# A change to a kernel

A Trainium2 kernel in Tile for eight cores. Each change is traced through the code before it is run; then its result is given, and at the end why.

## The inputs

From the reference program:

~~~python
D_MODEL = 1024
BATCH = 1
SEQ = 1024
DEPTH = 1
D_PLE = 256
RWKV_WIDTH = D_MODEL // 2
HEAD_SIZE = 64
N_HEADS = RWKV_WIDTH // HEAD_SIZE
POOL_WIDTH = D_MODEL - RWKV_WIDTH
POOL_WINDOWS = (2, 4, 8, 16)
N_POOL_GROUPS = len(POOL_WINDOWS)
POOL_GROUP = POOL_WIDTH // N_POOL_GROUPS
DECAY_LORA = 64
AAA_LORA = 64
GATE_LORA = 128
RWKV_SPLITS = (RWKV_WIDTH, 2 * RWKV_WIDTH, 3 * RWKV_WIDTH, 3 * RWKV_WIDTH + DECAY_LORA, 3 * RWKV_WIDTH + DECAY_LORA + AAA_LORA)
RWKV_IN = 3 * RWKV_WIDTH + DECAY_LORA + AAA_LORA + GATE_LORA
IN_WIDTH = RWKV_IN + POOL_WIDTH
D_FF = -(-8 * D_MODEL // (3 * 256)) * 256
ALPHA = (2.0 * DEPTH) ** 0.25
BETA = (8.0 * DEPTH) ** -0.25
LN_EPS = 1e-5
GN_EPS = 1e-5 * HEAD_SIZE
kernel_name = 'hybrid_rwkv7_pool_deepnorm'
~~~

The reference program's inputs, by name, type and shape, before any split over the cores:

~~~text
x: bfloat16 [1, 1024, 1024]
p: bfloat16 [1, 1, 1024, 256]
ln_in_g: bfloat16 [1024]
ln_in_b: bfloat16 [1024]
w_in: bfloat16 [1, 1024, 2304]
mu_shift: bfloat16 [1, 1792]
w0: bfloat16 [1, 512]
wl_up: bfloat16 [1, 64, 512]
a0: bfloat16 [1, 512]
al_up: bfloat16 [1, 64, 512]
gl_up: bfloat16 [1, 128, 512]
k_k: bfloat16 [1, 512]
k_a: bfloat16 [1, 512]
r_k: bfloat16 [1, 8, 64]
lnx_g: bfloat16 [1, 512]
lnx_b: bfloat16 [1, 512]
pool_w: bfloat16 [1, 4, 128, 128]
pool_scale: bfloat16 [1, 512]
w_out: bfloat16 [1, 1024, 1024]
ln1_g: bfloat16 [1, 1024]
ln1_b: bfloat16 [1, 1024]
ffn_gate: bfloat16 [1, 1024, 2816]
ffn_up: bfloat16 [1, 1024, 2816]
ffn_down: bfloat16 [1, 2816, 1024]
pl_proj: bfloat16 [1, 256, 1024]
pl_gate: bfloat16 [1, 1024, 1024]
ln2_g: bfloat16 [1, 1024]
ln2_b: bfloat16 [1, 1024]
~~~

## The kernel

This version passes the check below. Parts that the changes do not touch are left out, as marked.

~~~python
import ml_dtypes
import numpy as np
import concourse.bass as bass
from concourse import mybir
from concourse.kernels.custom_comms.mesh import tile_mesh_alltoall_device
from concourse.libnrt import PhysicalAddress, get_dma_mask_from_physical, logical_to_physical_core_id
from contextlib import ExitStack
AF = mybir.ActivationFunctionType
OP = mybir.AluOpType
BF = mybir.dt.bfloat16
F32 = mybir.dt.float32
ALL = ("core_a", "core_b", "hbm")
GROUPS = [list(range(8))]
CDEC = float(np.exp(-0.5))
ALPHA = float(2.0 ** 0.25)
LN_EPS = 1e-5
GN_EPS = 1e-5 * 64
NFF = 22
LEVELS = (2, 4, 8, 16, 32)
WIDE = ("ident", "rst", "up_s", "up_i", "cen", "ones")
HALF = ("id64", "us64", "u1", "l2", "l4", "l8", "l16", "l32")
KO = (0, 4, 1, 5, 2, 6, 3, 7)
# ... lines 23 to 43 left out
    def upper(b):
        return ((s // (2 * b)) == (t // (2 * b))) & ((t // b) % 2 == 1) & ((s // b) % 2 == 0)
# ... lines 46 to 71 left out
def kernel(tc, ins, outs):
    nc = tc.nc
    out = outs[0]
    V, A, G, PE, SP = nc.vector, nc.scalar, nc.gpsimd, nc.tensor, nc.sync
# ... lines 76 to 79 left out
    NT = tab.shape[1]
# ... lines 81 to 84 left out
    def cm(h, j):
        return (j // 2) * 4 + h * 2 + (j % 2)
    with ExitStack() as top:
# ... lines 88 to 92 left out
        masks = cp.tile([128, NT], BF, name="masks")
        wz = cp.tile([128, 512], BF, name="wz")
        V.memset(wz[:], 0.5)
        def warm(n, t):
            for _ in range(n):
                PE.matmul(t, lhsT=wz[:, 0:128], rhs=wz[:, 0:t.shape[-1]], start=True, stop=True)
        def mk(n):
            if n in WIDE:
                o = WIDE.index(n) * 128
                return masks[:, o:o + 128]
            o = len(WIDE) * 128 + HALF.index(n) * 64
            return masks[:, o:o + 64]
        ident = mk("ident")
        A.preload_act_table_set("natural_log_exp_and_others")
        xo = f1.tile([128, 1024], BF, name="xo")
        SP.dma_start(out=xo[:, 0:512], in_=ins["x"][0, :, 0:512])
        A.dma_start(out=xo[:, 512:1024], in_=ins["x"][0, :, 512:1024])
        vrA = f1.tile([18, 128], BF, name="vrA")
# ... lines 111 to 115 left out
        wsl = f1.tile([128, 8, 448], BF, name="wsl")
# ... lines 117 to 121 left out
        mub = f1.tile([128, 1, 64], BF, name="mub")
        for i_, o_ in ((0, 512),):
            SP.dma_start(out=mub[:, i_, :], in_=ins["mu_shift"][0:1, bass.ds(pid * 64 + o_, 64)].to_broadcast([128, 64]))
        wsh = f1.tile([128, 1, 8, 64], BF, name="wsh")
        vrB = f1.tile([10, 128], BF, name="vrB")
        vrC = fa.tile([20, 128], BF, name="vrC")
        def dup(r, n):
            return vrB[r:r + n, :].rearrange("j (h c) -> j h c", h=2)
        wal = cp.tile([128, 64], BF, name="wal")
# ... lines 131 to 142 left out
        glt = cp.tile([128, 64], BF, name="glt")
        lgx = cp.tile([128, 64], BF, name="lgx")
        lbx = cp.tile([128, 64], BF, name="lbx")
        bandt = cp.tile([128, 4, 128], BF, name="bandt")
        edget = cp.tile([128, 2, 4, 16], BF, name="edget")
        vecA = cp.tile([128, 18], F32, name="vecA")
        derl = cp.tile([128, 2], F32, name="derl")
        vec = cp.tile([128, 30], F32, name="vec")
        der = cp.tile([128, 16], F32, name="der")
        ybT = cp.tile([128, 4, 128], BF, name="ybT")
        ycat = cp.tile([128, 8, 64], BF, name="ycat")
        ysend = cp.tile([128, 8, 64], BF, name="ysend")
        pin = cp.tile([128, 256], BF, name="pin")
        plp = cp.tile([128, 2, 1024], BF, name="plp")
        hTo = cp.tile([128, 8, 130], BF, name="hTo")
        G.memset(hTo[:, :, 0:2], 0.0)
        hTa = cp.tile([128, 8, 128], BF, name="hTa")
        zs = cp.tile([128, 3, 2, 256], BF, name="zs")
        lgg = cp.tile([128, 8, 64], BF, name="lgg")
        bvg = cp.tile([128, 8, 64], BF, name="bvg")
        epsg = cp.tile([128, 1], F32, name="epsg")
        V.memset(epsg[:], GN_EPS)
        epsl = cp.tile([128, 1], F32, name="epsl")
        V.memset(epsl[:], LN_EPS)
        ln15 = cp.tile([128, 1], F32, name="ln15")
        V.memset(ln15[:], 15.0 * float(np.log(2.0)))
        rst = fa.tile([128, 4, 128], BF, name="rst")
        G.tensor_copy(out=rst[:], in_=mk("rst").unsqueeze(1).to_broadcast([128, 4, 128]))
        def ln_stats(halves, pool, tagp):
            st = pool.tile([128, 2, 6], F32, name=tagp + "st")
            mv = pool.tile([128, 2], F32, name=tagp + "mv")
            rs = pool.tile([128, 1], F32, name=tagp + "rs")
            nb = pool.tile([128, 1], F32, name=tagp + "nb")
            for q in range(2):
                V.bn_stats(out=st[:, q, :], in_=halves[q])
            V.bn_aggr(out=mv[:], in_=st[:])
            A.activation(rs[:], mv[:, 1:2], AF.Ln, bias=epsl[:])
            A.activation(rs[:], rs[:], AF.Exp, scale=-0.5)
            V.scalar_tensor_tensor(out=nb[:], in0=mv[:, 0:1], scalar=-1.0, in1=rs[:], op0=OP.mult, op1=OP.mult)
            return rs, nb
# ... lines 183 to 197 left out
        hTe = [f1.tile([128, 8, 4, 130], BF, name="hTe%d" % i) for i in range(2)]
        lsend = f1.tile([128, 2, 130], BF, name="lsend")
        lg = fa.tile([128, 8, 2, 130], BF, name="lg")
        pm = top.enter_context(tc.psum_pool(name="pm", bufs=1))
        def bank(shape, dt=F32, nm="b"):
            return pm.tile(shape, dt, name=nm, tag="ps", bufs=6)
        def bank2(shape, dt=F32, nm="c"):
            return pm.tile(shape, dt, name=nm, tag="psq", bufs=2)
        UN = {"k": (256, 8), "r": (320, 7), "v": (384, 9)}
        zp = {n: bank([128, 2, 256], F32, "z" + n) for n in UN}
        ACTE, PEE, DVEE = mybir.EngineType.Activation, mybir.EngineType.PE, mybir.EngineType.DVE
        zwarm = zp["v"][:].rearrange("p a b -> p (a b)")
        with tc.manual_schedule(engines={ACTE, PEE, DVEE}):
# ... lines 211 to 215 left out
            xh = f1.tile([128, 1024], BF, name="xh")
# ... lines 217 to 225 left out
            t1l = f1.tile([128, 2, 128], F32, name="t1l")
# ... lines 227 to 237 left out
            def vrows(r_, n_, o_):
                vps = bank2([128, 32], BF, "vps2")
                PE.transpose(vps[:, 0:n_], r_[:], ident[0:n_, 0:n_])
                V.tensor_copy(out=vec[:, o_:o_ + n_], in_=vps[:, 0:n_])
# ... lines 242 to 248 left out
        PLE = mybir.EngineType.Pool
# ... lines 250 to 261 left out
        wout = wp.tile([128, 8, 1024], BF, name="wout", offset=0)
        gate = [wp.tile([128, 8, 1408], BF, name="gate%d" % i, offset=16384 + i * 22528) for i in range(2)]
        up = [wp.tile([128, 8, 1408], BF, name="up0", offset=16384 + 45056)]
        wu = wp.tile([128, 8, 512], BF, name="wu", offset=16384 + 67584)
        seed = hTe[1][0:1, 0, 0, 2:3]
        G.tensor_copy(out=wu[0:1, 0, 0:1], in_=seed)
        hTl = cp.tile([128, 8, 32], BF, name="hTl")
# ... lines 269 to 271 left out
        poolw = cp.tile([128, 4, 128], BF, name="poolw")
# ... lines 273 to 282 left out
        def halo(piece):
            V.tensor_copy(out=hTe[piece][:, 1:8, :, 1], in_=hTe[piece][:, 0:7, :, 129])
        def zmm(n, piece, which=(0, 1), ks=range(4)):
            col = UN[n][0]
            taps = 2 if n == "k" else 1
            for tap in which[:taps]:
                for k in ks:
                    kk_ = piece * 4 + k
                    lt = wsl[:, kk_, col:col + 64] if tap == 0 else wsh[:, 0, kk_, :]
                    for q in range(2):
                        for h in range(2):
                            c0 = q * 4 + h * 2
                            PE.matmul(zp[n][64 * h:64 * h + 64, q, :], lhsT=lt, rhs=hTe[piece][:, c0:c0 + 2, k, 2 - tap:130 - tap], start=(piece == 0 and tap == 0 and k == 0 and q == 0), stop=(piece == 1 and tap == taps - 1 and k == 3 and q == 1))
        E32 = ("thw", "cs", "nrm", "csm")
        def ta(shape, dt, nm):
            if nm in ("sq", "rn", "rk"):
                return fa.tile(shape, dt, name=nm, tag="e16", bufs=2)
            if nm in E32:
                return fa.tile(shape, dt, name=nm, tag="e32", bufs=4)
            return fa.tile(shape, dt, name=nm)
# ... lines 303 to 330 left out
        def c4(t):
            return t[:].rearrange("p (a b) -> p a b", a=4)
        t1s = {}
        t2s = {}
        def shift_a(n):
            vi = UN[n][1]
            ps = zp[n]
            t1s[n] = t1 = fa.tile([128, 2, 256], F32, name="t1", tag="t1", bufs=1)
            t2s[n] = t_ = fa.tile([128, 2, 256], BF, name="t2", tag="t2", bufs=1)
            G.memset(t_[0:64, 0, 0:1], 0.0)
            A.activation(t1[:], ps[:], AF.Identity, scale=der[:, vi:vi + 1])
        def shift_b(n):
            vi = UN[n][1]
            ps, t_ = zp[n], t2s[n]
            A.activation(t_[:, :, 1:256], ps[:, :, 0:255], AF.Identity, scale=vec[:, vi:vi + 1])
            A.activation(t_[64:128, :, 0], ps[0:64, :, 255], AF.Identity, scale=vec[0:64, vi:vi + 1])
            A.activation(t_[0:64, 1, 0:1], ps[64:128, 0, 255:256], AF.Identity, scale=vec[64:128, vi:vi + 1])
        def shift_g(n):
            u = list(UN).index(n)
            G.tensor_tensor(out=zs[:, u], in0=t1s[n][:], in1=t2s[n][:], op=OP.add)
        R2 = (slice(0, 64), slice(64, 128))
        def half(n, k):
            return mk(n).unsqueeze(1).to_broadcast([128, k, 64])
        LTd = ta([128, 8, 64], BF, "LTd")
        LTo = ta([64, 8, 64], BF, "LTo")
        U = fa.tile([128, 8, 64], BF, name="U", tag="U", bufs=2)
        M = fa.tile([128, 8, 64], BF, name="M", tag="M", bufs=2)
        bks = {}
        def bscores(jp):
            bks[jp] = bk = [bank([128, 2, 128]) for _ in range(2)]
            for m in range(2):
                for h in range(2):
                    j = jp * 2 + m
                    hs = R2[h]
                    PE.matmul(bk[h][0:64, m, 0:128], lhsT=bn[hs, j, 0:64], rhs=aq[hs, j, 0, :], start=True, stop=True)
                    PE.matmul(bk[h][64:128, m, 0:64], lhsT=bn[hs, j, 64:128], rhs=aq[hs, j, 0, 64:128], start=True, stop=True)
        def bevac(jp):
            gs = slice(jp * 4, jp * 4 + 4)
            for h in range(2):
                c0 = cm(h, jp * 2)
                V.tensor_tensor(out=LTd[:, c0:c0 + 2, :], in0=bks[jp][h][:, :, 0:64], in1=half("us64", 2), op=OP.mult)
            V.tensor_tensor(out=LTd[:, gs, :], in0=LTd[:, gs, :], in1=half("id64", 4), op=OP.add)
            V.tensor_tensor(out=U[:, gs, :], in0=LTd[:, gs, :], in1=half("u1", 4), op=OP.mult)
            ps = bank2([128, 4, 64])
            for i in range(4):
                for r in R2:
                    PE.matmul(ps[r, i, :], lhsT=U[r, jp * 4 + i, :], rhs=mk("id64")[r, :], start=True, stop=True)
            A.copy(M[:, gs, :], ps[:])
        uT = cp.tile([128, 2, 512], BF, name="uT")
        ups = {}
        def umm(ks):
            if 0 in ks:
                ups[0] = bank2([128, 512], F32, "ups")
            for k in ks:
                PE.matmul(ups[0][:], lhsT=hTo[:, k, 2:130], rhs=wu[:, k, :], start=(k == 0), stop=(k == 7))
        def uhalo():
            ups[1] = bank([128, 512], F32, "uph")
            for a in range(2):
                for j in range(4):
                    PE.matmul(ups[1][32 * j:32 * j + 32, :], lhsT=hTl[:, 2 * j + a, :], rhs=wu[:, 2 * j + a, :], start=(a == 0), stop=(a == 1), tile_position=(0, 32 * j))
        with tc.manual_schedule(engines={ACTE, PEE, DVEE}):
# ... lines 392 to 422 left out
            kz = zp["k"][:].rearrange("p a b -> p (a b)")
            A.activation(kk[:], kz, AF.Identity, scale=vec[:, 4:5])
            V.tensor_tensor(out=sq[:], in0=kk[:], in1=kk[:], op=OP.mult)
            V.tensor_tensor(out=k2[:], in0=k2[:], in1=kz, op=OP.mult)
            psn = bank2([128, 512], F32, "psn")
            PE.matmul(psn[:], lhsT=mk("ones"), rhs=sq[:], start=True, stop=True)
            zmm("v", 0, ks=(2, 3))
            zmm("v", 1)
            for i in range(2):
                G.tensor_copy(out=hTl[:, i * 4:i * 4 + 4, :], in_=hTe[i][:, bass.ds(prev, 1), :, 98:130].rearrange("p r k t -> p (r k) t"))
            G.tensor_scalar(out=sgd[:], in0=sgd[:], scalar1=0.5, scalar2=0.5, op0=OP.mult, op1=OP.add)
            A.activation(eqx[:, :, 0], cs[:, :, 63], AF.Exp, scale=CDEC)
            A.activation(ek[:], csm[:], AF.Exp, scale=CDEC)
            A.activation(eqx[:, :, 1:129], csm[:], AF.Exp, scale=-CDEC)
            shift_a("r")
            QS = (slice(0, 256), slice(256, 512))
            for qs in QS:
                V.tensor_scalar(out=nrm[:, qs], in0=psn[:, qs], scalar1=1e-24, scalar2=None, op0=OP.max)
            for qs in QS:
                A.activation(nrm[:, qs], nrm[:, qs], AF.Ln, scale=float(2.0 ** 30))
                A.activation(rn[:, qs], nrm[:, qs], AF.Exp, bias=ln15[:], scale=-0.5)
            V.tensor_tensor(out=c4(ane), in0=c4(ane), in1=ek[:], op=OP.mult)
            for q in range(2):
                qs = QS[q]
                js = slice(q * 2, q * 2 + 2)
                V.tensor_tensor(out=kkn[:, qs], in0=kk[:, qs], in1=rn[:, qs], op=OP.mult)
                V.tensor_tensor(out=aq[:, js, 0, :], in0=c4(kkn)[:, js], in1=eqx[:, js, 0:128], op=OP.mult)
                V.tensor_tensor(out=bn[:, js], in0=c4(kkn)[:, js], in1=c4(ane)[:, js], op=OP.mult)
            A.activation(f64[:], e64[:], AF.Exp, scale=-CDEC)
            bscores(0)
            umm(range(2))
            bscores(1)
            for h in range(2):
                A.copy(ff[64 * h:64 * h + 64, :].rearrange("p (q m) -> p q m", q=2), f64[:].rearrange("p (q h m) -> p q h m", q=2, h=2)[:, :, h, :])
            umm(range(2, 4))
            shift_b("r")
            bevac(0)
            umm(range(4, 6))
            bevac(1)
            for jp in range(2):
                for h in range(2):
                    c0 = cm(h, jp * 2)
                    A.copy(LTo[:, c0:c0 + 2, :], bks[jp][h][0:64, :, 64:128])
        shift_g("r")
        G.tensor_tensor(out=aq[:, :, 1, :], in0=rz.rearrange("p (a b) -> p a b", a=4), in1=eqx[:, :, 1:129], op=OP.mult)
        G.tensor_tensor(out=kt[:], in0=c4(k2), in1=ek[:], op=OP.mult)
        bc = {}
        def bc_load(nm, pool, **kw):
            t = pool.tile([128, 1024], BF, name="bc_" + nm, **kw)
            if nm.startswith("ln1"):
                G.tensor_copy(out=t[0:1, 0:1], in_=ycat[0:1, 0, 0:1])
            SP.dma_start(out=t[:], in_=ins[nm][0].unsqueeze(0).to_broadcast([128, 1024]))
            bc[nm] = t
        gv = ins["ffn_gate"][0].rearrange("(k p) c -> p k c", p=128)
        uv = ins["ffn_up"][0].rearrange("(k p) c -> p k c", p=128)
        def w_load(wt, src, q):
            SP.dma_start(out=wt[q // 2][:, :, (q % 2) * 704:(q % 2) * 704 + 704], in_=src[:, :, q * 704:q * 704 + 704])
        def w_part(wt, src, lo, hi):
            SP.dma_start(out=wt[1][:, :, lo:hi], in_=src[:, :, 1408 + lo:1408 + hi])
        SP.dma_start(out=poolw[:], in_=ins["pool_w"][0].rearrange("g c d -> c g d"))
        SP.dma_start(out=wout[:], in_=ins["w_out"][0].rearrange("(k p) c -> p k c", p=128))
        SP.dma_start(out=glt[:], in_=ins["gl_up"][0])
        SP.dma_start(out=lgx[:], in_=ins["lnx_g"][0:1, :].to_broadcast([128, 64]))
        SP.dma_start(out=lbx[:], in_=ins["lnx_b"][0:1, :].to_broadcast([128, 64]))
        SP.dma_start(out=bandt[:].rearrange("p g t -> p (g t)"), in_=band_d[:, :])
        SP.dma_start(out=edget[:].rearrange("p a g t -> p (a g t)"), in_=edge_d[bass.ds(pid * 128, 128), :])
        w_load(gate, gv, 0)
        w_load(up, uv, 0)
        w_load(gate, gv, 1)
        w_load(up, uv, 1)
        SP.dma_start(out=pin[:], in_=ins["p"][0, 0])
        SP.dma_start(out=plp[:], in_=ins["pl_proj"][0].rearrange("(k p) c -> p k c", p=128))
        w_part(gate, gv, 0, 640)
        f1s.close()
        f2 = fbs.enter_context(tc.sbuf_pool(name="frontb", bufs=1, reuse_waits="tile"))
        def t2(shape, dt, nm):
            return f2.tile(shape, dt, name=nm)
        QbT = t2([128, 8, 128], BF, "QbT")
        AkT = t2([128, 8, 128], BF, "AkT")
        QkT = t2([128, 8, 128], BF, "QkT")
        U6 = t2([128, 8, 128], BF, "U6")
        vtok = t2([128, 8, 64], BF, "vtok")
        vcen = t2([128, 8, 64], BF, "vcen")
        ktok = t2([128, 8, 64], BF, "ktok")
        btok = t2([128, 8, 64], BF, "btok")
        ga = t2([128, 8, 2, 64], BF, "ga")
        gtok = t2([128, 8, 64], BF, "gtok")
        bon = t2([128, 8], F32, "bon")
        ones = t2([128, 1], BF, "ones")
        kh = ta([128, 4, 128], BF, "kh")
        bh = ta([128, 4, 128], BF, "bh")
        up_s = mk("up_s").unsqueeze(1)
        up_i = mk("up_i").unsqueeze(1)
        G.memset(U6[64:128, :, 0:64], 0.0)
        G.memset(ones[:], 1.0)
        dF = fa.tile([64, 8, 64], F32, name="dF", tag="e32", bufs=4)
        G.tensor_tensor(out=dF[:], in0=ident[0:64, 0:64].unsqueeze(1).to_broadcast([64, 8, 64]), in1=f64[:].unsqueeze(2).to_broadcast([64, 8, 64]), op=OP.mult)
        def level(M, U, b, f1_, f2_, f3_, fpe):
            last = b == 32
            X = fa.tile([128, 8, 64], BF, name="X", tag="X", bufs=2)
            M2 = fa.tile([128, 8, 64], BF, name="M2", tag="M", bufs=2)
            U2 = U6 if last else fa.tile([128, 8, 64], BF, name="U2", tag="U", bufs=2)
            for g in range(2):
                gs = slice(g * 4, g * 4 + 4)
                ps = bank([128, 4, 64])
                for i in range(4):
                    for r in R2:
                        PE.matmul(ps[r, i, :], lhsT=LTd[r, g * 4 + i, :], rhs=M[r, g * 4 + i, :], start=True, stop=True)
                V.tensor_tensor(out=X[:, gs, :], in0=ps[:], in1=half("l%d" % b, 4), op=OP.mult)
            fpe()
            f1_()
            pss = [bank([128, 4, 64]) for _ in range(2)]
            if b > 2:
                warm(1 if b == 4 else 2, pss[0][:].rearrange("p a b -> p (a b)"))
            for g in range(2):
                for i in range(4):
                    for r in R2[:1] if last else R2:
                        PE.matmul(pss[g][r, i, :], lhsT=U[r, g * 4 + i, :], rhs=X[r, g * 4 + i, :], start=True, stop=True)
            rows = R2[0] if last else slice(0, 128)
            A.copy(M2[rows, 0:4, :], pss[0][rows])
            f2_[0]()
            V.tensor_copy(out=M2[rows, 4:8, :], in_=pss[1][rows])
            f2_[1]()
            for g in range(2):
                gs = slice(g * 4, g * 4 + 4)
                ps = bank([128, 4, 64])
                for i in range(4):
                    for r in R2:
                        PE.matmul(ps[r, i, :], lhsT=X[r, g * 4 + i, :], rhs=U[r, g * 4 + i, :], start=True, stop=True)
                if last:
                    for r in R2:
                        A.copy(U2[r, gs, r], ps[r])
                else:
                    A.copy(U2[:, gs, :], ps[:])
            f3_()
            return M2, U2
        def none():
            pass
        kb = {}
        def kscores(jp, h):
            kb[jp, h] = bk = bank2([128, 2, 256])
            for m in range(2):
                j = jp * 2 + m
                PE.matmul(bk[:, m, :], lhsT=kt[R2[h], j, :], rhs=aq[R2[h], j, :, :].rearrange("p a b -> p (a b)"), start=True, stop=True)
        def amask(jp, h):
            c0 = cm(h, jp * 2)
            V.tensor_tensor(out=AkT[:, c0:c0 + 2, :], in0=kb[jp, h][:, :, 0:128], in1=up_s.to_broadcast([128, 2, 128]), op=OP.mult)
        def qmask(jp, h):
            c0 = cm(h, jp * 2)
            A.copy(QkT[:, c0:c0 + 2, :], kb[jp, h][:, :, 128:256])
            G.tensor_tensor(out=QkT[:, c0:c0 + 2, :], in0=QkT[:, c0:c0 + 2, :], in1=up_i.to_broadcast([128, 2, 128]), op=OP.mult)
        qb = {}
        def qscores(jp, h):
            qb[jp, h] = bk = bank2([128, 2, 128])
            for m in range(2):
                j = jp * 2 + m
                PE.matmul(bk[:, m, :], lhsT=bn[R2[h], j, :], rhs=aq[R2[h], j, 1, :], start=True, stop=True)
        def bmask(jp, h):
            c0 = cm(h, jp * 2)
            V.tensor_tensor(out=QbT[:, c0:c0 + 2, :], in0=qb[jp, h][:], in1=up_i.to_broadcast([128, 2, 128]), op=OP.mult)
        def totok(src, dst, cen=False, late=False):
            ps = bank([128, 4, 128], F32 if cen else BF, "tk")
            for j in range(4):
                if cen:
                    PE.matmul(ps[:, j, :], lhsT=src[:, j, :], rhs=mk("cen"), start=True, stop=True)
                else:
                    PE.transpose(ps[:, j, :], src[:, j, :], ident)
            def evac(q, cpy=A.copy):
                cpy(dst[:, q * 4:q * 4 + 4, :].rearrange("p (h m) c -> p m h c", h=2), ps[:, 2 * q:2 * q + 2, :].rearrange("p m (h c) -> p m h c", h=2))
            if late:
                return lambda q: evac(q, lambda o, i: V.tensor_copy(out=o, in_=i))
            evac(0)
            evac(1)
        vz4 = vz.rearrange("p (a b) -> p a b", a=4)
        def gatep():
            psg = bank([128, 8, 64])
            for c in range(8):
                PE.matmul(psg[:, c, :], lhsT=sgd[:, c, :], rhs=glt[:], start=True, stop=True)
            A.copy(gtok[:], psg[:])
        def bonus():
            for h in range(2):
                psb = bank([128, 8])
                for j in range(4):
                    c = cm(h, j)
                    PE.matmul(psb[:, c:c + 1], lhsT=rk[R2[h], j * 128:(j + 1) * 128], rhs=ones[R2[h], :], start=True, stop=True)
                A.copy(bon[:].rearrange("p (q h m) -> p q h m", q=2, h=2)[:, :, h], psb[:].rearrange("p (q h m) -> p q h m", q=2, h=2)[:, :, h])
        order.enter_context(tc.manual_schedule(engines={ACTE, PEE, DVEE}))
        if True:
            def vshift():
                shift_b("v")
                shift_g("v")
            M, U = level(M, U, 2, none, (none, none), lambda: (umm(range(6, 8)), uhalo(), shift_a("v"), A.copy(uT[:, 0, :], ups[0][:])), lambda: (vrows(vrC, 20, 10), totok(aq[:, :, 0, :], ga[:, :, 1, :])))
            G.tensor_copy(out=bandt[:, :, 0:16], in_=edget[:, 0])
            for j in range(4):
                G.tensor_scalar(out=bh[:, j, :], in0=bn[:, j, :], scalar1=ff[:, j:j + 1], scalar2=None, op0=OP.mult)
            M, U = level(M, U, 4, none, (lambda: amask(0, 0), none), lambda: (qmask(0, 0), vshift()), lambda: (kscores(0, 0)))
            for j in range(4):
                G.tensor_scalar(out=kh[:, j, :], in0=kt[:, j, :], scalar1=ff[:, j:j + 1], scalar2=None, op0=OP.mult)
            G.tensor_scalar(out=rk[:], in0=rz, scalar1=vec[:, 6:7], scalar2=None, op0=OP.mult)
            G.tensor_tensor(out=rk[:], in0=rk[:], in1=k2[:], op=OP.mult)
            M, U = level(M, U, 8, none, (lambda: amask(0, 1), lambda: bmask(0, 0)), lambda: (qmask(0, 1), gatep()), lambda: (kscores(0, 1), qscores(0, 0)))
            M, U = level(M, U, 16, none, (lambda: amask(1, 0), lambda: bmask(0, 1)), lambda: (qmask(1, 0), totok(vz4, vcen[:], True)), lambda: (kscores(1, 0), qscores(0, 1)))
            M, U = level(M, U, 32, none, (lambda: amask(1, 1), lambda: bmask(1, 0)), lambda: qmask(1, 1), lambda: (kscores(1, 1), qscores(1, 0)))
            dT = t2([128, 4, 128], BF, "dT")
            def pool_band():
                psd = bank([128, 4, 128], F32, "psd")
                for g in range(4):
                    PE.matmul(psd[:, g, :], lhsT=uT[:, 0, g * 128:g * 128 + 128], rhs=bandt[:, g, :], start=(g == 0), stop=False)
                for g in range(4):
                    PE.matmul(psd[:, g, 0:16], lhsT=uT[:, 1, g * 128:g * 128 + 128], rhs=edget[:, 1, g, :], start=False, stop=(g == 3))
                return psd
            def hmix(n):
                mix.append(bank([128, 512], F32, "mixp"))
                for k in range(4 * n, 4 * n + 4):
                    PE.matmul(mix[n][:, (k % 4) * 128:(k % 4) * 128 + 128], lhsT=hTa[:, k, :], rhs=ident, start=(k % 4 == 0), stop=False)
            mix = []
            X = fa.tile([128, 8, 64], BF, name="X6", tag="X", bufs=2)
            ps = bank([128, 8, 64])
            warm(2, ps[:].rearrange("p a b -> p (a b)"))
            for c in range(8):
                PE.matmul(ps[64:128, c, :], lhsT=LTo[:, c, :], rhs=M[0:64, c, :], start=True, stop=True)
            psA = bank([128, 8, 64])
            for c in range(8):
                PE.matmul(psA[:, c, :], lhsT=AkT[:, c, :], rhs=vcen[:, c, :], start=True, stop=True)
            V.tensor_copy(out=X[64:128, 0:4, :], in_=ps[64:128, 0:4, :])
            A.copy(X[64:128, 4:8, :], ps[64:128, 4:8, :])
            totok(bh[:], btok[:])
            vev = totok(vz4, vtok[:], late=True)
            ps = bank([128, 8, 64])
            warm(1, ps[:].rearrange("p a b -> p (a b)"))
            for c in range(8):
                PE.matmul(ps[0:64, c, :], lhsT=X[64:128, c, :], rhs=U[64:128, c, 64:128], start=True, stop=True)
            V.tensor_copy(out=ga[:, 0:4, 0, :], in_=psA[:, 0:4, :])
            A.copy(ga[:, 4:8, 0, :], psA[:, 4:8, :])
            vev(0)
            V.tensor_copy(out=U[0:64, 0:4, 64:128], in_=ps[0:64, 0:4, :])
            A.copy(U[0:64, 4:8, 64:128], ps[0:64, 4:8, :])
            qscores(1, 1)
            bonus()
            totok(kh[:], ktok[:])
            hmix(0)
            bmask(1, 1)
            vev(1)
            V.tensor_copy(out=uT[:, 1, :], in_=ups[1][:])
            ua = t2([128, 8, 2, 64], BF, "ua")
            for g in range(2):
                ps = bank([128, 4, 128])
                for i in range(4):
                    c = g * 4 + i
                    PE.matmul(ps[:, i, :], lhsT=U[:, c, :], rhs=ga[:, c].rearrange("p a b -> p (a b)"), start=True, stop=True)
                (V.tensor_copy if g == 0 else A.copy)(ua[:, g * 4:g * 4 + 4].rearrange("p c a b -> p c (a b)"), ps[:])
            PT = t2([64, 8, 64], BF, "PT")
            def pmap(g):
                gs = slice(g * 4, g * 4 + 4)
                psp = bank([64, 4, 64])
                for c in range(g * 4, g * 4 + 4):
                    PE.matmul(psp[:, c - g * 4, :], lhsT=ua[:, c, 1, :], rhs=btok[:, c, :], start=True, stop=True)
                V.tensor_tensor(out=PT[:, gs], in0=psp[:], in1=dF[:, gs], op=OP.add)
            QhT = t2([64, 8, 128], BF, "QhT")
            def qhat(cs_):
                ps = bank([64, 4, 128], F32, "qh")
                for i, c in enumerate(cs_):
                    h, j = (c % 4) // 2, (c // 4) * 2 + c % 2
                    PE.matmul(ps[:, i, :], lhsT=ua[:, c, 1, :], rhs=QbT[:, c, :], start=True, stop=False)
                    PE.matmul(ps[:, i, :], lhsT=ident[:, R2[h]], rhs=aq[:, j, 1, :], start=False, stop=True)
                A.copy(QhT[:, cs_.start:cs_.stop, :], ps[:, 0:len(cs_), :])
            ssq = t2([128, 8], F32, "ssq")
            ysq = fa.tile([128, 8, 64], F32, name="ysq", tag="e32", bufs=4)
            yc = fa.tile([128, 8, 64], BF, name="yc", tag="e16", bufs=2)
            def gn(lo, hi, pso):
                c_ = slice(lo, hi)
                def a1():
                    A.activation(ysq[:, c_], pso[:], AF.Square)
                    V.tensor_reduce(out=ssq[:, c_], in_=ysq[:, c_], axis=mybir.AxisListType.X, op=OP.add)
                def a2():
                    V.tensor_tensor(out=yc[:, c_], in0=pso[:], in1=lgg[:, c_], op=OP.mult)
                    A.activation(ssq[:, c_], ssq[:, c_], AF.Ln, bias=epsg[:], scale=1.0 / 64)
                    A.activation(ssq[:, c_], ssq[:, c_], AF.Exp, scale=-0.5)
                def a3():
                    for c in range(lo, hi):
                        if c == 7:
                            G.tensor_scalar(out=yc[:, c, :], in0=yc[:, c, :], scalar1=ssq[:, c:c + 1], scalar2=None, op0=OP.mult)
                            G.tensor_tensor(out=ysend[:, c, :], in0=yc[:, c, :], in1=bvg[:, c, :], op=OP.add)
                            continue
                        V.scalar_tensor_tensor(out=ysend[:, c, :], in0=yc[:, c, :], scalar=ssq[:, c:c + 1], in1=bvg[:, c, :], op0=OP.mult, op1=OP.add)
                return [a1, a2, a3]
            todo = []
            psos = {}
            Ss = {}
            psq = {}
            def base(c):
                if c < 7:
                    psq[c] = bank2([64, 64], F32, "psq")
                    PE.matmul(psq[c][:], lhsT=ktok[:, c, :], rhs=vcen[:, c, :], start=True, stop=False)
                    PE.matmul(psq[c][:], lhsT=btok[:, c, :], rhs=ua[:, c, 0, :], start=False, stop=(c == 0))
            def state(c):
                if c == 0:
                    base(0)
                base(c + 1)
                Ss[c] = Sn = f2.tile([64, 64], BF, name="S", tag="S", bufs=7)
                if c:
                    PE.matmul(psq[c][:], lhsT=PT[:, c, :], rhs=Ss[c - 1][:], start=False, stop=True)
                V.tensor_copy(out=Sn[:], in_=psq[c][:])
            def opart(c):
                for lo, hi in ((0, 4), (4, 8)):
                    if c == lo:
                        pso = bank([128, hi - lo, 64], F32, "pso")
                        for c_ in range(lo, hi):
                            psos[c_] = (pso, lo, hi)
                pso, lo, hi = psos[c]
                PE.matmul(pso[:, c - lo, :], lhsT=QkT[:, c, :], rhs=vcen[:, c, :], start=True, stop=False)
                PE.matmul(pso[:, c - lo, :], lhsT=QbT[:, c, :], rhs=ua[:, c, 0, :], start=False, stop=(c == 0))
            def spart(c):
                pso, lo, hi = psos[c]
                PE.matmul(pso[:, c - lo, :], lhsT=QhT[:, c, :], rhs=Ss[c - 1][:], start=False, stop=True)
                if c == hi - 1:
                    todo.append(gn(lo, hi, pso))
            def ymix(n, ks):
                for k in ks:
                    PE.matmul(mix[n][:], lhsT=ybT[:, k, :], rhs=wout[:, 4 + k, n * 512:n * 512 + 512], start=False, stop=False)
            G.tensor_tensor(out=bvg[:], in0=vtok[:], in1=bon[:].unsqueeze(2).to_broadcast([128, 8, 64]), op=OP.mult)
            G.tensor_tensor(out=bvg[:], in0=bvg[:], in1=lbx[:].unsqueeze(1).to_broadcast([128, 8, 64]), op=OP.add)
            G.tensor_tensor(out=bvg[:], in0=bvg[:], in1=gtok[:], op=OP.mult)
            G.tensor_tensor(out=lgg[:], in0=gtok[:], in1=lgx[:].unsqueeze(1).to_broadcast([128, 8, 64]), op=OP.mult)
            psd = pool_band()
            hmix(1)
            A.copy(dT[:], psd[:])
            pmap(0)
            state(0)
            pmap(1)
            psy = bank([128, 4, 128], F32, "psy")
            psyf = psy[:].rearrange("p a b -> p (a b)")
            warm(1, psyf)
            state(1)
            qhat(range(1, 4))
            state(2)
            opart(0)
            opart(1)
            warm(1, psyf)
            state(3)
            spart(1)
            warm(2, psyf)
            state(4)
            opart(2)
            spart(2)
            opart(3)
            spart(3)
            g0, = todo
            qhat(range(4, 6))
            state(5)
            g0[0]()
            qhat(range(6, 8))
            opart(4)
            spart(4)
            state(6)
            g0[1]()
            opart(5)
            spart(5)
            opart(6)
            spart(6)
            opart(7)
            spart(7)
            for g in range(4):
                PE.matmul(psy[:, g, :], lhsT=poolw[:, g, :], rhs=dT[:, g, :], start=True, stop=True)
            wps = bank([128, 512], F32, "wps")
            warm(2, wps[:])
            g0[2]()
            g1 = todo[1]
            g1[0]()
            for g in range(2):
                A.activation(ybT[:, g, :], psy[:, g, :], AF.Identity, scale=vec[:, 10 + g:11 + g])
            g1[1]()
            for g in range(2, 4):
                A.activation(ybT[:, g, :], psy[:, g, :], AF.Identity, scale=vec[:, 10 + g:11 + g])
            g1[2]()
            pps = bank2([128, 2, 128], BF, "ppT")
            for k in range(2):
                PE.transpose(pps[:, k, :], pin[:, k * 128:(k + 1) * 128], ident)
            pT = cp.tile([128, 2, 128], BF, name="pT")
            ymix(0, range(4))
            ymix(1, range(4))
            A.copy(pT[:], pps[:])
            warm(1, wps[:])
        tile_mesh_alltoall_device(tc, ycat[:], ysend[:], replica_groups=GROUPS)
        fbs.close()
        fas.close()
        up.append(wp.tile([128, 8, 1408], BF, name="up1", offset=16384 + 67584))
        for o_ in (640, 1024):
            G.tensor_copy(out=gate[1][0:1, 0, o_:o_ + 1], in_=ycat[0:1, 0, 0:1])
        for o_ in (0, 512, 960):
            G.tensor_copy(out=up[1][0:1, 0, o_:o_ + 1], in_=ycat[0:1, 0, 0:1])
        with tc.sbuf_pool(name="back", bufs=1, reuse_waits="tile") as bp:
            pp = bp.tile([128, 1024], BF, name="pp")
            w_part(up, uv, 0, 512)
            for glo, ghi, lo, hi in ((640, 1024, 512, 960), (1024, 1408, 960, 1408)):
                w_part(gate, gv, glo, ghi)
                w_part(up, uv, lo, hi)
            down = bp.tile([128, NFF, 1024], BF, name="down")
            if True:
                yps = [bank([128, 2, 128], BF, "yps") for _ in range(2)]
                yaT = bp.tile([128, 4, 128], BF, name="yaT")
                for k in range(4):
                    PE.transpose(yps[k // 2][:, k % 2, :], ycat[:, 2 * k:2 * k + 2, :].rearrange("p a b -> p (a b)"), ident)
                V.tensor_copy(out=yaT[:, 0:2], in_=yps[0][:])
                A.copy(yaT[:, 2:4], yps[1][:])
                l1cuts = ((0, 512), (512, 768), (768, 1024))
                for lo, hi in l1cuts:
                    for k in range(4):
                        PE.matmul(mix[lo // 512][:, lo % 512:lo % 512 + hi - lo], lhsT=yaT[:, k, :], rhs=wout[:, k, lo:hi], start=False, stop=(k == 3 and hi % 512 == 0))
                bc_load("ln1_g", bp)
                bc_load("ln1_b", bp)
                plg = wp.tile([128, 8, 1024], BF, name="plg", offset=0)
                SP.dma_start(out=plg[:], in_=ins["pl_gate"][0].rearrange("(k p) c -> p k c", p=128))
                G.tensor_copy(out=down[0:1, 0, :].rearrange("p (q c) -> p q c", q=2)[:, :, 0], in_=ycat[0:1, 0, 0:2])
                G.tensor_copy(out=down[0:1, 11, 512:513], in_=ycat[0:1, 0, 0:1])
                dv = ins["ffn_down"][0].rearrange("(k p) c -> p k c", p=128)
                cuts = ((0, 512), (512, 896), (896, 1024))
                SP.dma_start(out=down[:, :, 0:512], in_=dv[:, :, 0:512])
                for f0, f1_ in ((0, 11), (11, 22)):
                    SP.dma_start(out=down[:, f0:f1_, 512:1024], in_=dv[:, f0:f1_, 512:1024])
                x1 = bp.tile([128, 1024], BF, name="x1", tag="x1", bufs=1)
                st1 = bp.tile([128, 3, 6], F32, name="st1")
                mv1 = bp.tile([128, 2], F32, name="mv1")
                rs1 = bp.tile([128, 1], F32, name="rs1")
                nb1 = bp.tile([128, 1], F32, name="nb1")
                for n, (lo, hi) in enumerate(l1cuts):
                    V.bn_stats(out=st1[:, n, :], in_=mix[lo // 512][:, lo % 512:lo % 512 + hi - lo])
                V.bn_aggr(out=mv1[:], in_=st1[:])
                A.activation(rs1[:], mv1[:, 1:2], AF.Ln, bias=epsl[:])
                A.activation(rs1[:], rs1[:], AF.Exp, scale=-0.5)
                V.scalar_tensor_tensor(out=nb1[:], in0=mv1[:, 0:1], scalar=-1.0, in1=rs1[:], op0=OP.mult, op1=OP.mult)
                for lo, hi in ((0, 128), (128, 256), (256, 512)):
                    V.tensor_scalar(out=x1[:, lo:hi], in0=mix[0][:, lo:hi], scalar1=mv1[:, 0:1], scalar2=rs1[:], op0=OP.subtract, op1=OP.mult)
                    A.activation(x1[:, 512 + lo:512 + hi], mix[1][:, lo:hi], AF.Identity, bias=nb1[:], scale=rs1[:])
                h1T = bp.tile([128, 8, 128], BF, name="h1T")
                pqs = []
                for n in range(2):
                    pq = bank2([128, 512], F32, "ppp")
                    pqs.append(pq)
                    warm(2, pq[:])
                    for k in range(2):
                        PE.matmul(pq[:], lhsT=pT[:, k, :], rhs=plp[:, k, n * 512:n * 512 + 512], start=(k == 0), stop=(k == 1))
                transpose_affine(x1, h1T, vec, 14, 22, KO, (0, 1, 2, 3))
                for n in range(2):
                    A.copy(pp[:, n * 512:n * 512 + 512], pqs[n][:])
                hb = bp.tile([128, 1024], BF, name="hb")
                G.tensor_tensor(out=hb[:], in0=x1[:], in1=bc["ln1_g"][:], op=OP.mult)
                G.tensor_tensor(out=hb[:], in0=hb[:], in1=bc["ln1_b"][:], op=OP.add)
                fT = bp.tile([128, NFF, 128], BF, name="fT")
                for b in range(6):
                    nb_ = min(4, NFF - 4 * b)
                    pg = bank([128, nb_, 128], F32, "pg")
                    pu = bank([128, nb_, 128], F32, "pu")
                    for wt, ps in ((gate, pg), (up, pu)):
                        first = b == 0 and wt is gate
                        for i, k in [(i, k) for k in KO for i in range(nb_)] if first else [(i, k) for i in range(nb_) for k in range(8)]:
                            f = 4 * b + i
                            PE.matmul(ps[:, i, :], lhsT=wt[f // 11][:, k, (f % 11) * 128:(f % 11) * 128 + 128], rhs=h1T[:, k, :], start=(i == 0 and k == 0) if first else (k == 0), stop=(i == nb_ - 1 and k == KO[-1]) if first else (k == 7))
                    sl = bp.tile([128, 4, 128], BF, name="sl", tag="sl", bufs=2)
                    A.activation(sl[:, 0:nb_, :], pg[:], AF.Silu)
                    V.tensor_tensor(out=fT[:, 4 * b:4 * b + nb_, :], in0=sl[:, 0:nb_, :], in1=pu[:], op=OP.mult)
                ee = bp.tile([128, 1024], F32, name="ee", tag="ee", bufs=1)
                for n in range(2):
                    ns = slice(n * 512, n * 512 + 512)
                    ps = bank([128, 512], F32, "plps")
                    for k in range(8):
                        PE.matmul(ps[:], lhsT=h1T[:, k, :], rhs=plg[:, k, ns], start=(k == 0), stop=(k == 7))
                    A.activation(ee[:, ns], ps[:], AF.Tanh, scale=0.5)
                    V.tensor_scalar(out=ee[:, ns], in0=ee[:, ns], scalar1=0.5, scalar2=0.5, op0=OP.mult, op1=OP.add)
                    V.tensor_tensor(out=ee[:, ns], in0=ee[:, ns], in1=pp[:, ns], op=OP.mult)
                    V.scalar_tensor_tensor(out=ee[:, ns], in0=hb[:, ns], scalar=ALPHA, in1=ee[:, ns], op0=OP.mult, op1=OP.add)
                clo = cuts[2][0]
                eeb = bp.tile([128, 1024 - clo], BF, name="eeb")
                V.tensor_copy(out=eeb[:], in_=ee[:, clo:1024])
                bc_load("ln2_g", wp, offset=16384 + 16384)
                bc_load("ln2_b", wp, offset=16384 + 16384 + 2048)
                A.preload_act_table_set("natural_log_exp_and_others")
                outs_ = ((0, 256), (256, 512), (512, 768), (768, 1024))
                h2 = bp.tile([128, 1024], F32, name="h2")
                st = bp.tile([128, 3, 6], F32, name="l2st")
                mv = bp.tile([128, 2], F32, name="l2mv")
                rs = bp.tile([128, 1], F32, name="l2rs")
                nb = bp.tile([128, 1], F32, name="l2nb")
                for n, (lo, hi) in enumerate(cuts):
                    ps = bank2([128, hi - lo], F32, "dps")
                    if n == 2:
                        PE.matmul(ps[:], lhsT=ident, rhs=eeb[:], start=True, stop=False)
                    for f in range(NFF):
                        PE.matmul(ps[:], lhsT=fT[:, f, :], rhs=down[:, f, lo:hi], start=(f == 0 and n < 2), stop=(f == NFF - 1))
                    if n < 2:
                        V.tensor_tensor(out=h2[:, lo:hi], in0=ps[:], in1=ee[:, lo:hi], op=OP.add)
                    V.bn_stats(out=st[:, n, :], in_=h2[:, lo:hi] if n < 2 else ps[:])
                V.bn_aggr(out=mv[:], in_=st[:])
                A.activation(rs[:], mv[:, 1:2], AF.Ln, bias=epsl[:])
                A.activation(rs[:], rs[:], AF.Exp, scale=-0.5)
                ob = [wp.tile([128, hi - lo], BF, name="ob%d" % lo, offset=16384 + 16384 + 4096 + 2 * lo) for lo, hi in outs_]
                every = [wp.tile([128, 8, hi - lo], BF, name="every%d" % lo, offset=16384 + 16 * lo) for lo, hi in outs_]
                xh2 = bp.tile([128, 1024], BF, name="xh2", tag="x1", bufs=1)
                V.scalar_tensor_tensor(out=h2[:, 0:256], in0=h2[:, 0:256], scalar=mv[:, 0:1], in1=bc["ln2_g"][:, 0:256], op0=OP.subtract, op1=OP.mult)
                V.scalar_tensor_tensor(out=nb[:], in0=mv[:, 0:1], scalar=-1.0, in1=rs[:], op0=OP.mult, op1=OP.mult)
                V.scalar_tensor_tensor(out=ob[0][:], in0=h2[:, 0:256], scalar=rs[:], in1=bc["ln2_b"][:, 0:256], op0=OP.mult, op1=OP.add)
                for lo, hi in ((256, 512), (512, 768), (768, clo), (clo, 1024)):
                    A.activation(xh2[:, lo:hi], ps[:] if lo == clo else h2[:, lo:hi], AF.Identity, bias=nb[:], scale=rs[:])
                for n in range(1, 4):
                    lo, hi = outs_[n]
                    V.tensor_tensor(out=xh2[:, lo:hi], in0=xh2[:, lo:hi], in1=bc["ln2_g"][:, lo:hi], op=OP.mult)
                    V.tensor_tensor(out=ob[n][:], in0=xh2[:, lo:hi], in1=bc["ln2_b"][:, lo:hi], op=OP.add)
            order.close()
            with tc.collective(replica_groups=GROUPS, shared_outs=[e[:] for e in every], sems=2 * len(outs_)) as cc:
                for arm in tc.SwitchCoreId([PLE, mybir.EngineType.SP, ACTE], n=128):
                    rank = arm.logical % 8
                    phys = [logical_to_physical_core_id(arm.logical - rank + r, arm.node_id_4) for r in range(8)]
                    masks = [get_dma_mask_from_physical(phys[r], phys[0]) for r in range(8)]
                    if rank:
                        pa = PhysicalAddress.from_phys(phys[0], node_id=arm.node_id_4)
                        for n in range(len(outs_)):
                            cc.remote_dma(every[n][:, rank, :], ob[n][:], remote_sem=cc.sems[2 * n + rank // 4], pid=pa.pnc, routing_id=pa.rid, dma_engine_mask=masks[rank])
                    else:
                        cc.wait_entry_barrier(synchronizes=[e[:] for e in every])
                        sides = (range(1, 4), range(4, 8))
                        incs = [sum(masks[r].bit_count() for r in side) for side in sides]
                        def put(n, side):
                            lo, hi = outs_[n]
                            if side < 0:
                                A.dma_start(out=out[0, 0:128, lo:hi], in_=ob[n][:])
                                return
                            rs_ = sides[side]
                            here = every[n][:, rs_.start:rs_.stop, :]
                            cc.wait_inc(cc.sems[2 * n + side], incs[side], acquire=[here])
                            SP.dma_start(out=out[0, rs_.start * 128:rs_.stop * 128, lo:hi].rearrange("(r p) f -> p r f", p=128), in_=here)
# ... lines 953 to 955 left out
~~~

## The check

Each version is built for the chip and then run in the instruction-level simulator with its race detector on. The run must end, and the outputs must be finite and agree with the reference within bounds. A version can fail by a data race, a semaphore race, a deadlock, NaN or inf, wrong values, a read of memory that it has not written, or a refusal by the build. The simulator fills memory that was never written with NaN and refuses most reads of bytes that still belong to an earlier tile. Tile gives a tile its slot at its first write; tiles of one tag take their slots in the order in which the code first writes them, while other ready work may be reordered; a deadlock over slots is found when the kernel is built.

## Change 1, to the kernel above

~~~diff
--- before.py
+++ after.py
@@ -620,7 +620,7 @@
                 G.tensor_scalar(out=kh[:, j, :], in0=kt[:, j, :], scalar1=ff[:, j:j + 1], scalar2=None, op0=OP.mult)
             G.tensor_scalar(out=rk[:], in0=rz, scalar1=vec[:, 6:7], scalar2=None, op0=OP.mult)
             G.tensor_tensor(out=rk[:], in0=rk[:], in1=k2[:], op=OP.mult)
-            M, U = level(M, U, 8, none, (lambda: amask(0, 1), lambda: bmask(0, 0)), lambda: (qmask(0, 1), gatep()), lambda: (kscores(0, 1), qscores(0, 0)))
+            M, U = level(M, U, 8, none, (lambda: amask(0, 1), lambda: bmask(0, 0)), lambda: (qmask(0, 1),), lambda: (kscores(0, 1), qscores(0, 0)))
             M, U = level(M, U, 16, none, (lambda: amask(1, 0), lambda: bmask(0, 1)), lambda: (qmask(1, 0), totok(vz4, vcen[:], True)), lambda: (kscores(1, 0), qscores(0, 1)))
             M, U = level(M, U, 32, none, (lambda: amask(1, 1), lambda: bmask(1, 0)), lambda: qmask(1, 1), lambda: (kscores(1, 1), qscores(1, 0)))
             dT = t2([128, 4, 128], BF, "dT")
@@ -747,6 +747,7 @@
             psd = pool_band()
             hmix(1)
             A.copy(dT[:], psd[:])
+            gatep()
             pmap(0)
             state(0)
             pmap(1)
~~~

### Trace

1. Hunk 1 alters the `f3_` argument of the level-8 call: `lambda: (qmask(0, 1), gatep())` becomes `lambda: (qmask(0, 1),)`. It touches one `bank([128, 8, 64])` of tag "ps", eight matmuls over `sgd` and `glt`, and the write `A.copy(gtok[:], psg[:])`. Hunk 2 adds `gatep()` after `A.copy(dT[:], psd[:])` and before `pmap(0)`. It touches the same bank tag, operands and `gtok`, at a later place.

2. Hunk 1, the call shape. `level` runs `f3_()` once and ignores its value, so a one-element tuple is harmless. `qmask(0, 1)` still reads `kb[0, 1]`, filled by `fpe` of the same level through `kscores(0, 1)`. No explicit wait goes with the removed block, since Tile generates the semaphores. This closes.

3. Banks. `gatep` makes `psg` 8*64 fp32 = 2 KiB per partition, one whole bank. Tag "ps" has six slots. At the new place `mix[0]` and `mix[1]` hold two until the back section. `psd` is released by `A.copy(dT[:], psd[:])`, `psg` by the next ScalarE instruction, and then `pmap(0)` takes a bank for `psp`, freed by the VectorE add into `PT`. Could PE wait for a bank whose release stands behind PE's own later work? The two `ua` banks are emptied by `V.tensor_copy` and `A.copy` before this point in code order; at most `mix[0]`, `mix[1]`, `psd` and `psg` are then needed together before `pmap(0)`. Four of six fit, so no slot cycle comes from this bank.

4. Matmul flags. For c = 0, 3, 7 the matmul writes `psg[:, c, :]`, 64 columns each, with `start=True, stop=True`. Clearing bits across the bank does no harm because no column accumulates later. PSUM is read by ScalarE, which the Trainium skill's PSUM page allows. Operands are SBUF tiles as before; `glt` is loaded by the `SP.dma_start(out=glt[:], ...)` line well before. `sgd` has its last printed write in `G.tensor_scalar(out=sgd[:], ...)`; its allocation is in left-out lines, so nothing is claimed about its tag.

5. Who reads `gtok`, and when? The printed readers are two GpSimd lines: `G.tensor_tensor(out=bvg[:], in0=bvg[:], in1=gtok[:], op=OP.mult)` and `G.tensor_tensor(out=lgg[:], in0=gtok[:], in1=lgx[:]...)`. Both stand immediately before `psd = pool_band()`. The new order in the code is: `bvg` first product, `bvg` add, `bvg` times `gtok`, `lgg` from `gtok`, `pool_band()`, `hmix(1)`, `A.copy(dT...)`, and only then `gatep()`. The sole printed writer of `gtok` is `A.copy(gtok[:], psg[:])` inside `gatep`, which now runs once, after both readers.

6. Could the schedule still put the write ahead? Work may be reordered, but only among ready work that respects traced accesses. Tile traces dependencies in the order in which the code issues them. The reads come first, so the later copy becomes a write after a read: it waits for the readers, and no edge makes the readers wait for it. Reordering therefore cannot rescue the value.

7. Could `gtok` hold something valid at that time? `gtok = t2([128, 8, 64], BF, "gtok")` is a fresh tile of the pool "frontb", opened after `f1s.close()`. No memset touches it, unlike `ones` or `U6`. A tile gets its slot at its first write, and here the first access is a read. Its bytes are therefore either never written, filled with NaN, or still leftovers of the closed front pool. A read of 8*64 bf16 on all 128 partitions is thus a read of unwritten memory, not of a small stray edge.

8. What follows downstream: `lgg` enters `a2` as `in1=lgg[:, c_]` and `bvg` enters `a3` as `in1=bvg[:, c, :]`, so `ysend` and every output would be spoiled. That is a consequence of the earlier read, met later than the read itself.

9. Weighing: the call shape, banks, flags and operands all close. The read of `gtok` ahead of its only write is certain on every schedule, since program order fixes the dependency direction. The builder or the simulator should object at the read itself, before NaN in an output is reached; a complaint phrased as a slot cycle is a lesser possibility. The forecast is a failure by reading memory that was never written.

Verdict before the run: it reads memory that it has not written, or goes out of bounds (chance of passing: 2 in 100).

### Result

The version read memory that it had not written, or went out of bounds.

~~~text
concourse.bass_interp.WorkerFailure: Worker process crashed during simulation: 1 (exit code 1), 2 (exit code 1), 3 (exit code 1), 4 (exit code 1), 5 (exit code 1), 6 (exit code 1), 7 (exit code 1), 8 (exit code 1)
Worker 1 raised RuntimeError: Attempt to read data for sbuf tensor gtok_627 (id: 95) accessed memory that's potentially conflicting with
- hTe0_175 (line 198, id: 39)
(The other workers' errors are in this exception's `raised`, and on stderr.)
~~~

## Trying a fix

Steps 5 to 7 found this: `gtok_627` is read before its only write. `hTe0_175` (line 198) is step 7's leftover of the closed front pool. A repair must put both `gtok` readers behind `gatep()`; moving the readers keeps the new place that hunk 2 chose.

~~~diff
--- before.py
+++ after.py
@@ -743,10 +743,10 @@
             G.tensor_tensor(out=bvg[:], in0=vtok[:], in1=bon[:].unsqueeze(2).to_broadcast([128, 8, 64]), op=OP.mult)
             G.tensor_tensor(out=bvg[:], in0=bvg[:], in1=lbx[:].unsqueeze(1).to_broadcast([128, 8, 64]), op=OP.add)
-            G.tensor_tensor(out=bvg[:], in0=bvg[:], in1=gtok[:], op=OP.mult)
-            G.tensor_tensor(out=lgg[:], in0=gtok[:], in1=lgx[:].unsqueeze(1).to_broadcast([128, 8, 64]), op=OP.mult)
             psd = pool_band()
             hmix(1)
             A.copy(dT[:], psd[:])
             gatep()
+            G.tensor_tensor(out=bvg[:], in0=bvg[:], in1=gtok[:], op=OP.mult)
+            G.tensor_tensor(out=lgg[:], in0=gtok[:], in1=lgx[:].unsqueeze(1).to_broadcast([128, 8, 64]), op=OP.mult)
             pmap(0)
             state(0)
~~~

Both readers now follow `A.copy(gtok[:], psg[:])`, so Tile makes them wait for it, and `a2` and `a3` still come later as readers of `lgg` and `bvg`. `psg` is the new load on tag "ps": with `mix[0]`, `mix[1]` and `psd` it makes four of six banks, and its release precedes `pmap(0)`. What remains is the longer life of `sgd`, whose allocation is left out, and the later first write of `gtok` in "frontb". Both risks look small. Chance of passing: 91 in 100.

The patched version passed the check.

The run confirms that with both `gtok` readers behind `gatep()` the read is sound, and the wider bank use and longer life of `sgd` did no harm; it was not run on a chip. The patch cures the fault and keeps the new place of `gatep()`. Issuing `gatep()` just before the first reader of `gtok` would also put the write ahead of both reads.

## Why change 1 failed

The rule is the stated one: a tile gets its slot at its first write, and most reads of bytes that still belong to an earlier tile are refused. Before the change, the copy into `gtok` was issued in the level-8 call, so both readers waited for it. Which reader tripped is not printed. A chip would be harmed too: nothing makes the readers wait for the gate values, so stale bytes would enter `lgg`, `bvg` and `ysend` (not run).

The trace in hindsight. The forecast was right. Step 5 decided it, by listing the readers against the sole writer.

Step 3's count of four holds, since it speaks of the banks needed before `pmap(0)`; `psy = bank(...)` and the `pso` banks come later. With `psp`, which `pmap(0)` then takes, it is five of six, which still fit. The patched version uses the banks in the same order and passed.

Step 7 left open whether NaN or leftovers would be read; the result settles it as leftovers. Step 4 rightly made no claim about the tag of `sgd`, whose allocation is left out. Step 9's doubt about a slot cycle is settled: the build reached simulation.

To carry over. When a call that fills a tile is moved later, list every reader of that tile and check that the call is still issued before the first; under Tile a read issued ahead of its only write gets no edge from it.
